# Loading the last expert's down-projection weights in four pieces and starting its product piece by piece

A Trainium2 kernel in raw Bass, reviewed for correctness before it was run.

## The reference

~~~python
import math
import jax, jax.numpy as jnp
from jax import lax
import numpy as np
D_MODEL = 1024
BATCH = 1
SEQ = 512
DEPTH = 1
DEC_BATCH = 8
DEC_SEQ = 1
PAST_LEN = 512
PAGE_SIZE = 128
H_DIFF = 4
DH_DIFF = 64
H_DSA = 8
DH_DSA = 64
H_IDX = 8
DH_IDX = 64
TOPK_MAX = 256
N_GROUPS = 4
EXPERTS_PER_GROUP = 8
N_EXPERTS = N_GROUPS * EXPERTS_PER_GROUP
D_EXPERT = 512
TOP_K_EXPERTS = 2
ROPE_THETA = 10000.0
EPS = 1e-6
Q_BLOCK = 128
DSA_Q_BLOCK = 64
W_DIFF = H_DIFF * 2 * DH_DIFF
W_DSA = H_DSA * DH_DSA
W_IDX_Q = H_IDX * DH_IDX
SPLIT_SIZES = (W_DIFF, W_DIFF, W_DIFF, W_DSA, W_DSA, W_DSA, W_IDX_Q, DH_IDX, H_IDX, D_MODEL, D_MODEL)
P_TOTAL = 3 * W_DIFF + 3 * W_DSA + W_IDX_Q + DH_IDX + H_IDX + 2 * D_MODEL
kernel_name = 'diffattn_dsa_hiermoe_step'
def rmsnorm(x, g):
    xf = x.astype(jnp.float32)
    y = xf * lax.rsqrt(jnp.mean(xf * xf, axis=-1, keepdims=True) + EPS)
    return (y * g.astype(jnp.float32)).astype(x.dtype)
def rope(x, pos):
    half = x.shape[-1] // 2
    inv_freq = jnp.power(ROPE_THETA, -jnp.arange(half, dtype=jnp.float32) / half)
    ang = pos.astype(jnp.float32)[:, None] * inv_freq[None, :]
    cos = jnp.cos(ang)[:, None, :]
    sin = jnp.sin(ang)[:, None, :]
    xf = x.astype(jnp.float32)
    x1, x2 = xf[..., :half], xf[..., half:]
    return jnp.concatenate([x1 * cos - x2 * sin, x2 * cos + x1 * sin], axis=-1).astype(x.dtype)
def to_blocks(a, block):
    b, t = a.shape[:2]
    return jnp.moveaxis(a.reshape((b, t // block, block) + a.shape[2:]), 1, 0)
def from_blocks(a):
    a = jnp.moveaxis(a, 0, 1)
    return a.reshape((a.shape[0], a.shape[1] * a.shape[2]) + a.shape[3:])
def gather_pages(cache, page_table):
    g = cache[page_table]
    return g.reshape((g.shape[0], g.shape[1] * g.shape[2]) + g.shape[3:])
def diff_attention(q, k, v, q_pos, lam):
    s = jnp.einsum('bqhcd,bkhcd->bhcqk', q, k).astype(jnp.float32) * (DH_DIFF ** -0.5)
    causal = jnp.arange(k.shape[1])[None, :] <= q_pos[:, None]
    p = jax.nn.softmax(jnp.where(causal, s, -jnp.inf), axis=-1)
    a = p[:, :, 0] - lam * p[:, :, 1]
    return jnp.einsum('bhqk,bkhe->bqhe', a.astype(v.dtype), v)
def dsa_attention(q, k, v, q_idx, k_idx, w_idx, q_pos, k_sel):
    causal = jnp.arange(k.shape[1])[None, :] <= q_pos[:, None]
    dots = jnp.einsum('bqhd,bkd->bqhk', q_idx, k_idx).astype(jnp.float32) * (DH_IDX ** -0.5)
    score = jnp.einsum('bqhk,bqh->bqk', jax.nn.relu(dots), w_idx.astype(jnp.float32))
    score = jnp.where(causal[None], score, -jnp.inf)
    _, idx = lax.top_k(score, k_sel)
    valid = idx <= q_pos[None, :, None]
    k_g = jax.vmap(lambda rows, ii: rows[ii])(k, idx)
    v_g = jax.vmap(lambda rows, ii: rows[ii])(v, idx)
    s = jnp.einsum('bqhd,bqkhd->bhqk', q, k_g).astype(jnp.float32) * (DH_DSA ** -0.5)
    p = jax.nn.softmax(jnp.where(valid[:, None], s, -jnp.inf), axis=-1)
    return jnp.einsum('bhqk,bqkhd->bqhd', p.astype(v.dtype), v_g)
def token_mixing(x, pos, past, lam_init, k_sel, q_block, dsa_block,
                 g_mix, w_in, g_q_diff, g_k_diff, lam_q1, lam_k1, lam_q2, lam_k2, g_subln,
                 g_q_dsa, g_k_dsa, w_o_diff, w_o_dsa, w_out):
    b, t, _ = x.shape
    h = rmsnorm(x, g_mix)
    proj = h @ w_in
    points = np.cumsum(SPLIT_SIZES)[:-1].tolist()
    (q_d, k_d, v_d, q_s, k_s, v_s, q_i, k_i, w_i, gt_d, gt_s) = jnp.split(proj, points, axis=-1)
    q_d = rope(rmsnorm(q_d.reshape(b, t, 2 * H_DIFF, DH_DIFF), g_q_diff), pos).reshape(b, t, H_DIFF, 2, DH_DIFF)
    k_d = rope(rmsnorm(k_d.reshape(b, t, 2 * H_DIFF, DH_DIFF), g_k_diff), pos).reshape(b, t, H_DIFF, 2, DH_DIFF)
    v_d = v_d.reshape(b, t, H_DIFF, 2 * DH_DIFF)
    q_s = rope(rmsnorm(q_s.reshape(b, t, H_DSA, DH_DSA), g_q_dsa), pos)
    k_s = rope(rmsnorm(k_s.reshape(b, t, H_DSA, DH_DSA), g_k_dsa), pos)
    v_s = v_s.reshape(b, t, H_DSA, DH_DSA)
    q_i = rope(q_i.reshape(b, t, H_IDX, DH_IDX), pos)
    k_i = rope(k_i[:, :, None, :], pos)[:, :, 0]
    w_i = w_i * (H_IDX ** -0.5)
    rows = (k_d, v_d, k_s, v_s, k_i)
    if past is None:
        kd_all, vd_all, ks_all, vs_all, ki_all = rows
    else:
        kd_all = jnp.concatenate([past[0], k_d.astype(past[0].dtype)], axis=1)
        vd_all = jnp.concatenate([past[1], v_d.astype(past[1].dtype)], axis=1)
        ks_all = jnp.concatenate([past[2], k_s.astype(past[2].dtype)], axis=1)
        vs_all = jnp.concatenate([past[3], v_s.astype(past[3].dtype)], axis=1)
        ki_all = jnp.concatenate([past[4], k_i.astype(past[4].dtype)], axis=1)
    f32 = jnp.float32
    lam = (jnp.exp(jnp.sum(lam_q1.astype(f32) * lam_k1.astype(f32)))
           - jnp.exp(jnp.sum(lam_q2.astype(f32) * lam_k2.astype(f32))) + lam_init)
    if q_block is None:
        o_d = diff_attention(q_d, kd_all, vd_all, pos, lam)
        o_s = dsa_attention(q_s, ks_all, vs_all, q_i, ki_all, w_i, pos, k_sel)
    else:
        o_d = from_blocks(lax.map(
            lambda a: diff_attention(a[0], kd_all, vd_all, a[1], lam),
            (to_blocks(q_d, q_block), pos.reshape(-1, q_block))))
        o_s = from_blocks(lax.map(
            lambda a: dsa_attention(a[0], ks_all, vs_all, a[1], ki_all, a[2], a[3], k_sel),
            (to_blocks(q_s, dsa_block), to_blocks(q_i, dsa_block), to_blocks(w_i, dsa_block),
             pos.reshape(-1, dsa_block))))
    o_d = rmsnorm(o_d, g_subln) * (1.0 - lam_init)
    y_d = o_d.reshape(b, t, W_DIFF) @ w_o_diff
    y_s = o_s.reshape(b, t, W_DSA) @ w_o_dsa
    merged = jax.nn.sigmoid(gt_d) * y_d + jax.nn.sigmoid(gt_s) * y_s
    return x + merged @ w_out, rows
def hier_moe(x, g_ffn, w_group, w_router, w_gate, w_up, w_down):
    b, t, d = x.shape
    h = rmsnorm(x, g_ffn).reshape(b * t, d)
    g_logits = jnp.dot(h, w_group).astype(jnp.float32)
    g_prob = jax.nn.softmax(g_logits, axis=-1)
    g_sel = jnp.argmax(g_logits, axis=-1)
    g_w = jnp.take_along_axis(g_prob, g_sel[:, None], axis=-1)
    e_logits = jnp.dot(h, w_router).astype(jnp.float32).reshape(-1, N_GROUPS, EXPERTS_PER_GROUP)
    e_in_group = jnp.take_along_axis(e_logits, g_sel[:, None, None], axis=1)[:, 0]
    top_val, top_idx = lax.top_k(e_in_group, TOP_K_EXPERTS)
    top_w = jax.nn.softmax(top_val, axis=-1) * g_w
    expert_id = g_sel[:, None] * EXPERTS_PER_GROUP + top_idx
    combine = jnp.einsum('nk,nke->en', top_w,
                         jax.nn.one_hot(expert_id, N_EXPERTS, dtype=jnp.float32)).astype(h.dtype)
    def add_expert(acc, params):
        wg, wu, wd, c = params
        act = jax.nn.silu(h @ wg) * (h @ wu)
        return acc + (act @ wd) * c[:, None], None
    out, _ = lax.scan(add_expert, jnp.zeros_like(h), (w_gate, w_up, w_down, combine))
    return out.reshape(b, t, d)
def setup_inputs(seed: int = 0) -> dict:
    key = jax.random.key(seed)
    ks = jax.random.split(key, 32)
    n_pages = PAST_LEN // PAGE_SIZE
    n_used = DEC_BATCH * n_pages
    n_pool = n_used + max(1, n_used // 4)
    page_table = jax.random.permutation(ks[0], n_pool)[:n_used].reshape(DEC_BATCH, n_pages).astype(jnp.int32)
    def normal(k, shape, scale=1.0):
        return scale * jax.random.normal(k, shape, jnp.float32)
    def gain(k, shape):
        return 1.0 + 0.02 * jax.random.normal(k, shape, jnp.float32)
    return {
        'x_prompt': normal(ks[1], (BATCH, SEQ, D_MODEL)),
        'x_sample': normal(ks[2], (DEC_BATCH, DEC_SEQ, D_MODEL)),
        'cache_diff_k': normal(ks[3], (DEPTH, n_pool, PAGE_SIZE, H_DIFF, 2, DH_DIFF)),
        'cache_diff_v': normal(ks[4], (DEPTH, n_pool, PAGE_SIZE, H_DIFF, 2 * DH_DIFF)),
        'cache_dsa_k': normal(ks[5], (DEPTH, n_pool, PAGE_SIZE, H_DSA, DH_DSA)),
        'cache_dsa_v': normal(ks[6], (DEPTH, n_pool, PAGE_SIZE, H_DSA, DH_DSA)),
        'cache_idx_k': normal(ks[7], (DEPTH, n_pool, PAGE_SIZE, DH_IDX)),
        'page_table': page_table,
        'g_mix': gain(ks[8], (DEPTH, D_MODEL)),
        'w_in': normal(ks[9], (DEPTH, D_MODEL, P_TOTAL), D_MODEL ** -0.5),
        'g_q_diff': gain(ks[10], (DEPTH, DH_DIFF)),
        'g_k_diff': gain(ks[11], (DEPTH, DH_DIFF)),
        'lam_q1': normal(ks[12], (DEPTH, DH_DIFF), 0.1),
        'lam_k1': normal(ks[13], (DEPTH, DH_DIFF), 0.1),
        'lam_q2': normal(ks[14], (DEPTH, DH_DIFF), 0.1),
        'lam_k2': normal(ks[15], (DEPTH, DH_DIFF), 0.1),
        'g_subln': gain(ks[16], (DEPTH, 2 * DH_DIFF)),
        'g_q_dsa': gain(ks[17], (DEPTH, DH_DSA)),
        'g_k_dsa': gain(ks[18], (DEPTH, DH_DSA)),
        'w_o_diff': normal(ks[19], (DEPTH, W_DIFF, D_MODEL), W_DIFF ** -0.5),
        'w_o_dsa': normal(ks[20], (DEPTH, W_DSA, D_MODEL), W_DSA ** -0.5),
        'w_out': normal(ks[21], (DEPTH, D_MODEL, D_MODEL), D_MODEL ** -0.5),
        'g_ffn': gain(ks[22], (DEPTH, D_MODEL)),
        'w_group': normal(ks[23], (DEPTH, D_MODEL, N_GROUPS), D_MODEL ** -0.5),
        'w_router': normal(ks[24], (DEPTH, D_MODEL, N_EXPERTS), D_MODEL ** -0.5),
        'w_gate': normal(ks[25], (DEPTH, N_EXPERTS, D_MODEL, D_EXPERT), D_MODEL ** -0.5),
        'w_up': normal(ks[26], (DEPTH, N_EXPERTS, D_MODEL, D_EXPERT), D_MODEL ** -0.5),
        'w_down': normal(ks[27], (DEPTH, N_EXPERTS, D_EXPERT, D_MODEL), D_EXPERT ** -0.5),
    }
def reference(x_prompt, x_sample, cache_diff_k, cache_diff_v, cache_dsa_k, cache_dsa_v, cache_idx_k,
              page_table, g_mix, w_in, g_q_diff, g_k_diff, lam_q1, lam_k1, lam_q2, lam_k2, g_subln,
              g_q_dsa, g_k_dsa, w_o_diff, w_o_dsa, w_out, g_ffn, w_group, w_router, w_gate, w_up, w_down):
    seq = x_prompt.shape[1]
    dec_seq = x_sample.shape[1]
    past_len = page_table.shape[1] * cache_diff_k.shape[2]
    pos_p = jnp.arange(seq, dtype=jnp.int32)
    pos_s = past_len + jnp.arange(dec_seq, dtype=jnp.int32)
    k_sel_p = min(TOPK_MAX, seq // 4)
    k_sel_s = min(TOPK_MAX, (past_len + dec_seq) // 4)
    y_p, y_s = x_prompt, x_sample
    rows_p, rows_s = [], []
    for l in range(DEPTH):
        lam_init = 0.8 - 0.6 * math.exp(-0.3 * l)
        mix_params = (g_mix[l], w_in[l], g_q_diff[l], g_k_diff[l], lam_q1[l], lam_k1[l], lam_q2[l], lam_k2[l],
                      g_subln[l], g_q_dsa[l], g_k_dsa[l], w_o_diff[l], w_o_dsa[l], w_out[l])
        moe_params = (g_ffn[l], w_group[l], w_router[l], w_gate[l], w_up[l], w_down[l])
        past = (gather_pages(cache_diff_k[l], page_table), gather_pages(cache_diff_v[l], page_table),
                gather_pages(cache_dsa_k[l], page_table), gather_pages(cache_dsa_v[l], page_table),
                gather_pages(cache_idx_k[l], page_table))
        y_p, r_p = token_mixing(y_p, pos_p, None, lam_init, k_sel_p, Q_BLOCK, DSA_Q_BLOCK, *mix_params)
        y_p = y_p + hier_moe(y_p, *moe_params)
        y_s, r_s = token_mixing(y_s, pos_s, past, lam_init, k_sel_s, None, None, *mix_params)
        y_s = y_s + hier_moe(y_s, *moe_params)
        rows_p.append(r_p)
        rows_s.append(r_s)
    new_diff_k_p = jnp.stack([r[0] for r in rows_p])
    new_diff_v_p = jnp.stack([r[1] for r in rows_p])
    new_dsa_k_p = jnp.stack([r[2] for r in rows_p])
    new_dsa_v_p = jnp.stack([r[3] for r in rows_p])
    new_idx_k_p = jnp.stack([r[4] for r in rows_p])
    new_diff_k_s = jnp.stack([r[0] for r in rows_s])
    new_diff_v_s = jnp.stack([r[1] for r in rows_s])
    new_dsa_k_s = jnp.stack([r[2] for r in rows_s])
    new_dsa_v_s = jnp.stack([r[3] for r in rows_s])
    new_idx_k_s = jnp.stack([r[4] for r in rows_s])
    return (y_p, y_s, new_diff_k_p, new_diff_v_p, new_dsa_k_p, new_dsa_v_p, new_idx_k_p,
            new_diff_k_s, new_diff_v_s, new_dsa_k_s, new_dsa_v_s, new_idx_k_s)
_drawn_inputs = setup_inputs
def setup_inputs(seed=0):
    import zlib
    import numpy as np
    out = dict(_drawn_inputs(seed))
    spreads = {}
    factors = {'g_k_diff': 2.704, 'lam_q2': 20.354, 'g_q_dsa': 8.0, 'g_k_dsa': 2.853, 'g_subln': 3.162}
    for name, (base, spread) in spreads.items():
        noise = np.random.default_rng([zlib.crc32(name.encode()), seed]).standard_normal(out[name].shape)
        drawn = base * np.exp(spread * noise) if base else spread * noise
        out[name] = __import__('jax').numpy.asarray(drawn.astype(out[name].dtype))
    for name, factor in factors.items():
        out[name] = (out[name] * factor).astype(out[name].dtype)
    return out
~~~

## The kernel before

This version passed the check below.

Parts that the change does not touch are left out, as marked.

~~~python
import concourse.bass as bass
from concourse import mybir
from contextlib import ExitStack
import numpy as np
F32, I32 = mybir.dt.float32, mybir.dt.int32
ALU = mybir.AluOpType
ACT = mybir.ActivationFunctionType
AX = mybir.AxisListType
D = 1024
KD = D // 128
SEQ, NS = 512, 8
NT = SEQ // 128
TILES = NT + 1
TOK = SEQ + NS
ROWS = [128] * NT + [NS]
H, DH = 8, 64
W = H * DH
NB = W // 128
PAGE, NPAGE = 128, 4
PAST = PAGE * NPAGE
TOPK = 128
P_TOTAL = 7 * W + DH + H + 2 * D
OFF = dict(qd=0, kd=W, vd=2 * W, qs=3 * W, ks=4 * W, vs=5 * W, qi=6 * W, kw=7 * W,
           gd=7 * W + DH + H, gs=7 * W + DH + H + D)
NG, EG = 4, 8
NE = NG * EG
DE = 512
CAP = 64
NX = 2 * TOK // CAP
NBLK = NE + NX
NO_ROW = 65536.0
DEPTH = 3
EPS = 1e-6
LAM_INIT = 0.2
MASKED, TAKEN = -2.0e38, -3.0e38
C_ID, C_LT, C_ONE, C_CM = 0, 128, 256, 384
C_E, C_ET, C_HM, C_IOTA, C_TOK, C_THR, C_MH, C_PAR = 896, 960, 968, 976, 1040, 1045, 1061, 1069
C_DH, C_DB, C_SB, C_END = 1070, 1074, 1082, 1086
# ... lines 39 to 75 left out
ORDER = ["qi", "kw", "ks", "qs", "vs", "kd", "qd", "vd"]
UNITS = [(k, i) for k in ORDER for i in range(TILES)]
NORMED = ("ks", "qs", "kd", "qd")
TURNED = ("qi", "kw") + NORMED
STORED = ("kw", "ks", "kd", "vs", "vd")
WIDTH = {k: W for k in ORDER} | {"kw": DH + H}
NEXT_COLUMNS = [(OFF[k], WIDTH[k]) for k in ORDER] + [(OFF["gd"], W), (OFF["gd"] + W, W)]
# ... lines 83 to 102 left out
def normalise_inputs(nc, io, s):
    with ExitStack() as ctx:
        sq = ctx.enter_context(nc.sbuf_tensor("n_sq", [128, D], F32))
        ms = ctx.enter_context(nc.sbuf_tensor("n_ms", [128, TILES], F32))
        rs = ctx.enter_context(nc.sbuf_tensor("n_rs", [128, TILES], F32))
        xn = ctx.enter_context(nc.sbuf_tensor("n_xn", [128, 2, D], F32))
        tp = ctx.enter_context(nc.psum_tensor("n_tp", [128, 2, 4, 128], F32))
        sem = lambda n: s.first_sems.append(nc.alloc_semaphore("n_" + n)) or s.first_sems[-1]
# ... lines 111 to 171 left out
IDX_FROM = 12
IDX_STEPS = [(t, h) for t in range(1, NT) for h in range(H)]
TK_ROUNDS = TOPK // 8
KEPT_PAGES = 3
PAIRS = NS // 2
def project(nc, io, s):
    U = len(UNITS)
    with ExitStack() as ctx:
        sb = lambda n, sh, dt=F32: ctx.enter_context(nc.sbuf_tensor("p_" + n, sh, dt))
        ps = lambda n, sh: ctx.enter_context(nc.psum_tensor("p_" + n, sh, F32))
        sem = lambda n: s.next_sems.append(nc.alloc_semaphore("p_" + n)) or s.next_sems[-1]
# ... lines 183 to 196 left out
        relu_s = sb("relu_s", [64, PAST + 1])
        wcol, wtmp, ew = sb("wcol", [64, 1]), sb("wtmp", [64, H]), sb("ew", [64, NS])
        z = [ps(f"z{n}", [128, W]) for n in range(3)]
        tp = [ps(f"tp{n}", [128, W]) for n in range(2)]
# ... lines 201 to 213 left out
        SAMPLE_AT = IDX_FROM
        X_SAMPLE = PAIRS + 3
# ... lines 216 to 270 left out
        def _(pe):
            nt = ne = 0
            def turn(u):
                nonlocal nt
                if u < 0 or not is_turned(UNITS[u]):
                    return
                k, i = UNITS[u]
# ... lines 278 to 298 left out
            for u in range(U + 2):
# ... lines 300 to 342 left out
                if u == SAMPLE_AT + 1:
                    pe.wait_ge(samp, 3)
                    bank = take_bank()
                    nc.tensor.matmul(bank[0:NS, :], ew[:], relu_s[:, 0:PAST], start=True, stop=True).then_inc(x_ready, 1)
                    bank = take_bank()
                    nc.tensor.matmul(bank[0:NS, 0:1], ew[:], relu_s[:, PAST:PAST + 1], start=True, stop=True).then_inc(x_ready, 1)
        @block.scalar
        def _(act):
            ns = nt = nx = nz = 0
            for u in range(U + 2):
# ... lines 353 to 371 left out
                if v >= 0 and is_turned(UNITS[v]):
# ... lines 373 to 383 left out
                    else:
                        dst = (qiT if k == "qi" else s.T[k])[:, :, 128 * i:128 * i + p]
                        ins = nc.scalar.copy(dst, bank[:, 0:NB * p].rearrange("f (j t) -> f j t", j=NB))
                    if not (k == "qi" and i == NT):
                        ins.then_inc(turn_out, 1)
                    else:
# ... lines 390 to 428 left out
        def _(dve):
# ... lines 430 to 508 left out
            for u in range(U):
# ... lines 510 to 537 left out
                if u == SAMPLE_AT:
# ... lines 539 to 541 left out
                    link(nc.vector.tensor_reduce(wcol[:], wtmp[:], AX.X, ALU.add))
                    link(nc.vector.tensor_scalar(ew[:], s.c[0:64, C_ET:C_HM], wcol[:], None, ALU.mult))
                    dve.sem_inc(samp, 1)
                    dve.sem_inc(x_free, 1)
# ... lines 546 to 557 left out
KQV = dict(d=("qd", "kd", "vd"), s=("qs", "ks", "vs"))
A_UNITS = [(t, kind, h) for t in range(NT) for kind in "ds" for h in range(H)]
JOBS = [(t, kind, h if kind == "s" else h // 2, n) for n, (t, kind, h) in enumerate(A_UNITS) if kind == "s" or h % 2]
JOB_OF = {n: next(q for q, j in enumerate(JOBS) if j[3] >= n) for n in range(len(A_UNITS))}
LAG = 3
STEPS = len(A_UNITS) + LAG + 1
PASSES = [(k, c) for k in range(2) for c in range(2)]
GATES = [(q, i) for q in range(len(PASSES)) for i in range(TILES)]
GATE_PARTS = [(u, j) for u, (q, i) in enumerate(GATES) for j in range(KD if i < NT else 1)]
GATE_FROM, GATE_RATE = 1, 2
# ... lines 568 to 570 left out
GATE_DONE = [next(n for n in range(STEPS + 1) if (u, KD - 1 if i < NT else 0) in gate_parts(n)) for u, (q, i) in enumerate(GATES)]
SQUARES_OF_TILE = [max(n for n, (t, kind, h) in enumerate(A_UNITS) if (t, kind) == (tile, "d")) for tile in range(NT)]
KEYS = [(k, b, n) for k in "ds" for b in range(NS) for n in range(NPAGE)]
KEY_FROM, KEY_PLACES = 3, 4
CACHE = dict(kd="cache_diff_k", ks="cache_dsa_k", vd="cache_diff_v", vs="cache_dsa_v")
def attend_prompt(nc, io, s):
    UN, JN = len(A_UNITS), len(JOBS)
    with ExitStack() as ctx:
        sb = lambda n, sh, dt=F32: ctx.enter_context(nc.sbuf_tensor("a_" + n, sh, dt))
        ps = lambda n, sh: ctx.enter_context(nc.psum_tensor("a_" + n, sh, F32))
        sem = lambda n: ctx.enter_context(nc.semaphore("a_" + n))
# ... lines 582 to 587 left out
        S = [ps(f"S{n}", [128, W]) for n in range(2)]
        T = [ps(f"T{n}", [128, W]) for n in range(2)]
        O = [ps(f"O{n}", [128, W]) for n in range(2)]
        G = [ps(f"G{n}", [128, W]) for n in range(2)]
# ... lines 592 to 861 left out
SLOTS_A = len(PASSES) * NT
RING = 3
PRODUCTS = [(q, i) for q in range(2) for i in range(NT)] + [(q, i) for i in range(NT) for q in range(2, 4)]
PRODUCTS += [(q, NT) for q in range(4)]
PLACES = 8
VALUES_AT = {}
# ... lines 868 to 870 left out
SOFTMAX_AT = {1: "d", 6: "s"}
OD_AT = 7
PAGES = [(c, b, n) for _sl in range(SLOTS_A) for c, bs in (VALUES_AT.get(_sl, ("", [])),) for b in bs for n in range(NPAGE)]
OUT_TILES = [0, 1, NT, 2, 3]
HW = DE // 2
EXTRA_AT = 2
EXPERT_WEIGHTS = ("w_gate", "w_up", "w_down")
def load_expert(eng, io, s, e, n):
    eng.dma_start(s.ew[n][e % DEPTH], s.expert(io[EXPERT_WEIGHTS[n]], e, n)).then_inc(s.ew_in[n][e % DEPTH], 16)
def merge(nc, io, s):
    R = NS * H
    with ExitStack() as ctx:
        sb = lambda n, sh, dt=F32: ctx.enter_context(nc.sbuf_tensor("g_" + n, sh, dt))
        ps = lambda n, sh: ctx.enter_context(nc.psum_tensor("g_" + n, sh, F32))
        sem = lambda n: ctx.enter_context(nc.semaphore("g_" + n))
# ... lines 886 to 890 left out
        B = [ps(f"B{n}", [128, W]) for n in range(2)]
# ... lines 892 to 902 left out
        S = [S0, P]
# ... lines 904 to 936 left out
        def _(sp):
# ... lines 938 to 949 left out
            for e in range(2):
                for n in range(3):
                    load_expert(sp, io, s, e, n)
            sp.wait_ge(turned, 2 * TILES)
            load_expert(sp, io, s, 2, 0)
            sp.wait_ge(summed, 2 * TILES - 1)
            load_expert(sp, io, s, 2, 1)
            sp.wait_ge(summed, 2 * TILES)
            load_expert(sp, io, s, 2, 2)
        @block.gpsimd
        def _(pool):
# ... lines 961 to 1270 left out
        def _(dve):
# ... lines 1272 to 1365 left out
            def decide(i):
# ... lines 1367 to 1369 left out
                LG = ring[2][0:p, 64 * (a % 2):64 * (a % 2) + NG]
                LE = ring[2][0:p, 64 * (a % 2) + NG:64 * (a % 2) + NG + NE]
# ... lines 1372 to 1389 left out
            def place(i):
                a, p = order(i), ROWS[i]
                oh, rank = s.oh[0:p, i], s.rank[0:p, i]
                dve.wait_ge(ranked, a + 1)
                if a:
                    dve.wait_ge(tabled, a)
                RK = ring[2][0:p, 128 + 32 * (a % 2):160 + 32 * (a % 2)]
                link(v.tensor_tensor(prank[0:p], bcast(RK, 2, 1), oh, ALU.mult))
                link(v.tensor_reduce(rank, prank[0:p], AX.X, ALU.add))
                v.tensor_tensor(Rk[0:p, :, 0, :], bcast(iota(CAP)[0:p], 2, 1), bcast(rank, CAP, 2), ALU.is_equal)
                v.tensor_scalar(Wk[0:p, 0], oh, s.c[0:p, C_TOK + i:C_TOK + i + 1], None, ALU.mult).then_inc(tab_in, 1)
            def share(i):
                a, p = order(i), ROWS[i]
                oh, rank, wt = s.oh[0:p, i], s.rank[0:p, i], s.wt[0:p, i]
                v.tensor_tensor(Rk[0:p, :, 1, :], bcast(iota(CAP)[0:p], 2, 1), bcast(rank, CAP, 2), ALU.is_equal)
                dve.wait_ge(weighed, 2 * a + 2)
                link(v.tensor_scalar(gden[0:p], dl[0:p], 1.0, gs[0:p], ALU.add, ALU.mult))
                link(v.reciprocal(wt[:, 0:1], gden[0:p]))
                link(v.tensor_tensor(wt[:, 1:2], wt[:, 0:1], dl[0:p], ALU.mult))
                for k in range(2):
                    last = v.tensor_scalar(Wk[0:p, 1, k], oh[:, k, :], wt[:, k:k + 1], None, ALU.mult)
                last.then_inc(shares_in, 1)
                link(v.tensor_tensor(s.Cpre[0:p], s.Cpre[0:p], C[0:p], ALU.add))
            dve.wait_ge(sel_up, 1)
            link(v.tensor_copy(selb[:, 0:PAST], P[0:R, :]))
            link(v.tensor_copy(selb[:, PAST:PAST + 1], O[0:R, 0:1]))
            dve.sem_inc(sel_read, 1)
            for i, k in enumerate("ds"):
                link(v.tensor_tensor(prod[0:NS, :], s.row["q" + k], s.row["k" + k], ALU.mult))
                link(v.tensor_reduce(nk[:, i, :], prod[0:NS, :].rearrange("p (h d) -> p h d", h=H), AX.X, ALU.add))
            dve.sem_inc(nk_ready, 1)
            link(v.memset(s.oh[:], 0.0))
            link(v.memset(s.rank[:], 0.0))
            link(v.memset(s.wt[:], 0.0))
            link(v.memset(s.Cpre[:], 0.0))
            jb = lambda ap: ap.rearrange("p (j b) -> p j b", j=NB)
            for sl in range(SLOTS_A):
                if sl - 1 in SOFTMAX_AT:
                    largest(SOFTMAX_AT[sl - 1])
                if sl == OD_AT:
                    own_heads(0)
                if sl == OD_AT + 1:
                    dve.wait_ge(ext_ready, 1)
                    link(v.tensor_copy(od[:], S0[:, 0:NB * NS]))
                    v.tensor_tensor(oq[:], od[:], od[:], ALU.mult).then_inc(oq_ready, 1)
                if sl == OD_AT + 3:
                    dve.wait_ge(o_sum, 1)
                    v.tensor_scalar(orr[:], S0[:, 64:64 + NB * NS], 1.0 / (2 * DH), EPS, ALU.mult, ALU.add).then_inc(orr_ready, 1)
                    own_heads(1)
                if sl == OD_AT + 4:
                    dve.wait_ge(o_rs, 1)
                    link(v.tensor_scalar(orr[:], orx[:], s.gsub[:], None, ALU.mult))
                    v.tensor_tensor(s.oT["d"][:, :, SEQ:TOK], jb(od[:]), jb(orr[:]), ALU.mult).then_inc(oT_ready, 1)
                    samples_out(0, S0[:, 128:144])
                if sl == SLOTS_A - 3:
                    own_heads(2)
                if sl == SLOTS_A - 1:
                    samples_out(1, O[:, 0:16])
                if sl - 1 in SOFTMAX_AT:
                    weigh(SOFTMAX_AT[sl - 1])
                merge_tile(sl)
                if sl == 1:
                    dve.wait_ge(nk_up, 1)
                    link(v.tensor_tensor(nkh[:], O[0:R, 16:32].rearrange("r (c h) -> r c h", c=2), bcast(s.c[0:R, C_HM:C_IOTA], 2, 1), ALU.mult))
                    link(v.tensor_reduce(snew[:], nkh[:], AX.X, ALU.add))
                    dve.sem_inc(nk_read, 1)
                if sl - 1 in SOFTMAX_AT:
                    weights_turned(SOFTMAX_AT[sl - 1])
            branches()
            add_x(0, 0)
            fold_gain()
            add_x(0, 1)
            add_x(1, 0)
            decide(0)
            add_x(1, 1)
            place(0)
            share(0)
            add_x(NT, 0)
            add_x(NT, 1)
            decide(1)
            add_x(2, 0)
            place(1)
            share(1)
            decide(NT)
            add_x(2, 1)
            place(NT)
            share(NT)
            decide(2)
            add_x(3, 0)
            place(2)
            share(2)
            add_x(3, 1)
            decide(3)
            place(3)
            dve.wait_ge(tabled, TILES)
            link(v.tensor_scalar(unfilled, TBt[0:CAP, :], 0.0, NO_ROW, ALU.is_equal, ALU.mult))
            v.scalar_tensor_tensor(s.table[:, 0:NE], TBt[0:CAP, :], -1.0, unfilled, ALU.add, ALU.add).then_inc(table_ready, 1)
            link(v.tensor_scalar(early, TBt[0:CAP, :], 1.0 + SEQ, NO_ROW, ALU.is_lt, ALU.mult))
            link(v.scalar_tensor_tensor(s.to_s[:, 0:NE], TBt[0:CAP, :], -1.0 - SEQ, early, ALU.add, ALU.add))
            share(3)
            dve.wait_ge(tabled, TILES + 1)
            v.tensor_copy(s.share[:, 0:NE], TBw)
def experts(nc, io, s):
    with ExitStack() as ctx:
        sb = lambda n, sh, dt=F32: ctx.enter_context(nc.sbuf_tensor("e_" + n, sh, dt))
        ps = lambda n, sh: ctx.enter_context(nc.psum_tensor("e_" + n, sh, F32))
        sem = lambda n: ctx.enter_context(nc.semaphore("e_" + n))
        idx = sb("idx", [CAP, 2], I32)
        xg = s.xg
        xT = sb("xT", [128, 2, KD, CAP])
        sig, den, a = sb("sig", [128, HW]), sb("den", [128, HW]), sb("a", [128, HW])
        aT = sb("aT", [128, 2, 128])
        y = [sb(f"y{n}", [CAP, D]) for n in range(2)]
        TX, AT = ps("TX", [128, KD, CAP]), s.bankO[:, 0:256].rearrange("p (f t) -> p f t", f=2)
        CT, TB = s.bankO[:, 320:320 + NE], s.bankO[:, 352:352 + 2 * NX]
        spare = s.x[:].rearrange("p t d -> p (t d)")
        M = 2 * TILES
        cnt, xe, Xi, Xex = (spare[:, NE * n:NE * n + NE] for n in range(4))
        X, slot, few, blk, rl = (spare[:, 128 + 10 * n:138 + 10 * n] for n in range(5))
        eid = spare[:, 180:180 + NX + 1]
        unfilled, early = spare[0:CAP, 200:200 + NX], spare[0:CAP, 216:216 + NX]
        cmp = spare[:, 256:256 + NE * NX].rearrange("p (a b) -> p a b", a=NE)
        cmpe = spare[:, 768:768 + NE * NX].rearrange("p (b e) -> p b e", b=NX)
        big = spare[:, 1280:1280 + M * NE].rearrange("p (m e) -> p m e", m=M)
        cmpb = spare[:, 1600:1600 + M * NX].rearrange("p (m b) -> p m b", m=M)
        Bk = spare[:, 1760:1760 + M * NX].rearrange("p (m b) -> p m b", m=M)
        Wk = spare[:, 1920:1920 + 2 * M * NX].rearrange("p (m x b) -> p m x b", m=M, x=2)
        Rk = spare[:, 2240:2240 + M * 2 * CAP].rearrange("p (m c) -> p m c", m=M)
        G, U, Y = ([ps(f"{k}{n}", [128, w]) for n in range(2)] for k, w in (("G", W), ("U", W), ("Y", W)))
        (x_turned, xT_out, g_done, u_done, gated, chain, a_ready, a_turned, aT_out, d_done, y_out, idx_ready, x_started, y_added, y_passed, counted, extra_chain, extra_in,
         extra_tabled, extra_ready, extra_counted) = map(sem, (
            "x_turned xT_out g_done u_done gated chain a_ready a_turned aT_out d_done y_out idx_ready x_started y_added y_passed counted extra_chain extra_in "
            "extra_tabled extra_ready extra_counted").split())
        xg_in = s.xg_in
        block = ctx.enter_context(nc.Block())
        own = lambda ap, h: ap.rearrange("p (q f) -> p q f", f=4)[:, :, 2 * h:2 * h + 2]
        pair = lambda ap: ap.rearrange("p (q f) -> p q f", f=2)
        every = lambda ap, f: ap.rearrange("p (q f) -> p f q", f=2)[:, f, :]
        uses = lambda j: len(range(j, NE, DEPTH))
        def turn_rows(j):
            for b in range(KD):
                last = nc.tensor.transpose(TX[:, b, :], xg[j][:, 128 * b:128 * b + 128], s.ident[0:CAP, 0:CAP])
            return last
        def up_product(bank, j, n, r):
            for b in range(KD):
                for h in range(2):
                    last = nc.tensor.matmul(pair(bank[CAP * h:CAP * h + CAP, 0:HW]), xT[:, j, b, :], own(s.ew[n][r][:, b, :], h),
                                            start=b == 0, stop=b == KD - 1)
            return last
        def turn_hidden():
            for f in range(2):
                last = nc.tensor.transpose(AT[:, f, :], every(a[:], f), s.ident[:])
            return last
        def down_product(bank, r):
            for b in range(4):
                for h in range(2):
                    last = nc.tensor.matmul(bank[CAP * h:CAP * h + CAP, :], aT[:, b % 2, CAP * (b // 2):CAP * (b // 2) + CAP],
                                            s.ew[2][r][:, b, W * h:W * h + W], start=b == 0, stop=b == 3)
            return last
        def extra_blocks(eng):
            eng.wait_ge(extra_counted, 1)
            return eng.value_load(s.ctl[0:1, NX:NX + 1], min_val=0, max_val=NX)
        def extra(eng, step, n=None):
            n = extra_blocks(eng) if n is None else n
            with eng.If(n > 0):
                eng.wait_ge(extra_ready, 1)
                with eng.Fori(0, n) as b:
                    step(eng, b)
                eng.nop()
            eng.nop()
        @block.sync
        def _(sp):
            for e in range(DEPTH, NE):
                for n, done in enumerate((g_done, u_done, d_done)):
                    sp.wait_ge(done, e - DEPTH + 1)
                    load_expert(sp, io, s, e, n)
            def step(sp, b):
                e = sp.value_load(s.ctl[0:1, bass.ds(b, 1)], min_val=0, max_val=NE - 1)
                sp.wait_ge(y_out, b + NE)
                for n, wt in enumerate(EXPERT_WEIGHTS):
                    sp.dma_start(s.ew[n][0], s.expert(io[wt], e, n)).then_inc(s.ew_in[n][0], 16)
                sp.nop()
            extra(sp, step)
            sp.wait_ge(y_added, 32 * NE)
        @block.tensor
        def _(pe):
            def rows(e):
                pe.wait_ge(xg_in[e % 2], 16 * (e // 2 + 1))
                if e:
                    pe.wait_ge(xT_out, e)
                turn_rows(e % 2).then_inc(x_turned, 1)
            nc.tensor.matmul(CT, s.c[:, C_ONE:C_CM], s.Cpre[:], start=True, stop=True, skip_group_check=True).then_inc(counted, 1)
            rows(0)
            for e in range(NE):
                r, j = e % DEPTH, e % 2
                if e == EXTRA_AT + 3:
                    pe.wait_ge(extra_in, 1)
                    for m in range(M):
                        p = ROWS[m // 2]
                        last = nc.tensor.matmul(TB, Rk[0:p, m, :], Wk[0:p, m].rearrange("p x b -> p (x b)"), start=m == 0, stop=m == M - 1,
                                                skip_group_check=True)
                    last.then_inc(extra_tabled, 1)
                pe.wait_ge(xT_out, e + 1)
                if e >= 2:
                    pe.wait_ge(a_ready, e - 1)
                pe.wait_ge(s.ew_in[0][r], 16 * (e // DEPTH + 1))
                up_product(G[j], j, 0, r).then_inc(g_done, 1)
                pe.wait_ge(s.ew_in[1][r], 16 * (e // DEPTH + 1))
                up_product(U[j], j, 1, r).then_inc(u_done, 1)
                if e + 1 < NE:
                    rows(e + 1)
                pe.wait_ge(a_ready, e + 1)
                if e:
                    pe.wait_ge(aT_out, e)
                turn_hidden().then_inc(a_turned, 1)
                pe.wait_ge(aT_out, e + 1)
                pe.wait_ge(s.ew_in[2][r], 16 * (e // DEPTH + 1))
                if e >= 2:
                    pe.wait_ge(y_out, e - 1)
                down_product(Y[j], r).then_inc(d_done, 1)
            def step(pe, b):
                pe.wait_ge(xg_in[0], b * 16 + NE * 8 + 16)
                pe.wait_ge(y_out, b + NE)
                pe.sem_inc(x_started, 1)
                turn_rows(0).then_inc(x_turned, 1)
                pe.wait_ge(xT_out, b + NE + 1)
                pe.wait_ge(s.ew_in[0][0], b * 16 + uses(0) * 16 + 16)
                up_product(G[0], 0, 0, 0).then_inc(g_done, 1)
                pe.wait_ge(s.ew_in[1][0], b * 16 + uses(0) * 16 + 16)
                up_product(U[0], 0, 1, 0).then_inc(u_done, 1)
                pe.wait_ge(a_ready, b + NE + 1)
                turn_hidden().then_inc(a_turned, 1)
                pe.wait_ge(aT_out, b + NE + 1)
                pe.wait_ge(s.ew_in[2][0], b * 16 + uses(0) * 16 + 16)
                down_product(Y[0], 0).then_inc(d_done, 1)
                pe.nop()
            extra(pe, step)
        @block.scalar
        def _(act):
            for e in range(NE):
                j = e % 2
                act.wait_ge(g_done, e + 1)
                if e:
                    act.wait_ge(a_ready, e)
                nc.scalar.activation(sig[:], G[j][:, 0:HW], ACT.Sigmoid).then_inc(gated, 1)
                act.wait_ge(d_done, e + 1)
                if e >= 2:
                    act.wait_ge(y_added, 32 * (e - 1))
                for h in range(2):
                    last = nc.scalar.activation(y[j][:, W * h:W * h + W], Y[j][CAP * h:CAP * h + CAP, :], ACT.Copy,
                                                scale=s.share[CAP * h:CAP * h + CAP, e:e + 1])
                last.then_inc(y_out, 1)
            def step(act, b):
                act.wait_ge(g_done, b + NE + 1)
                nc.scalar.activation(sig[:], G[0][:, 0:HW], ACT.Sigmoid).then_inc(gated, 1)
                act.wait_ge(d_done, b + NE + 1)
                act.wait_ge(y_added, b * 32 + NE * 32)
                for h in range(2):
                    last = nc.scalar.activation(y[0][:, W * h:W * h + W], Y[0][CAP * h:CAP * h + CAP, :], ACT.Copy,
                                                scale=s.share[CAP * h:CAP * h + CAP, bass.ds(b + NE, 1)])
                last.then_inc(y_out, 1)
                act.nop()
            extra(act, step)
        @block.vector
        def _(dve):
            v = nc.vector
            def spread(e):
                dve.wait_ge(x_turned, e + 1)
                if e >= 2:
                    dve.wait_ge(u_done, e - 1)
                v.tensor_tensor(xT[:, e % 2], TX[:], bcast(s.gffn[:], CAP, 2), ALU.mult).then_inc(xT_out, 1)
            link = Chain(dve, extra_chain)
            iota = lambda n: s.c[:, C_IOTA:C_IOTA + n]
            oh, rank = s.oh[:].rearrange("p t k e -> p (t k) e"), s.rank[:].rearrange("p t k -> p (t k)")
            wt = s.wt[:].rearrange("p t k -> p (t k)")
            def blocks_of_experts():
                dve.wait_ge(s.x_stored, 16 * TILES)
                dve.wait_ge(counted, 1)
                link(v.tensor_copy(cnt, CT))
                link(v.tensor_tensor(cmp, bcast(cnt, NX, 2), bcast(s.c[:, C_THR:C_MH], NE, 1), ALU.is_gt))
                link(v.tensor_reduce(xe, cmp, AX.X, ALU.add))
                link(v.tensor_tensor_scan(Xi, s.c[:, C_ONE:C_ONE + NE], xe, 0.0, ALU.mult, ALU.add))
                link(v.tensor_tensor(Xex, Xi, xe, ALU.subtract))
                link(v.tensor_tensor(cmpe, bcast(Xi, NX, 1), bcast(iota(NX), NE, 2), ALU.is_le))
                link(v.tensor_reduce(eid[:, 0:NX], cmpe, AX.X, ALU.add))
                link(v.tensor_scalar(eid[:, 0:NX], eid[:, 0:NX], float(NE - 1), None, ALU.min))
                link(v.tensor_copy(eid[:, NX:NX + 1], Xi[:, NE - 1:NE]))
                v.tensor_copy(s.ctl[:], eid[0:1, :]).then_inc(extra_counted, 1)
            def slots_of_blocks():
                link(v.tensor_tensor(big, oh, bcast(Xex, M, 1), ALU.mult))
                link(v.tensor_reduce(X, big, AX.X, ALU.add))
                link(v.tensor_scalar(X, X, -1.0, float(CAP), ALU.add, ALU.mult))
                link(v.tensor_tensor(slot, X, rank, ALU.add))
                link(v.tensor_scalar(few, rank, float(CAP), -1.0e6, ALU.is_lt, ALU.mult))
                link(v.tensor_tensor(slot, slot, few, ALU.add))
                link(v.tensor_tensor(cmpb, bcast(slot, NX, 2), bcast(s.c[:, C_THR:C_MH], M, 1), ALU.is_ge))
                link(v.tensor_reduce(blk, cmpb, AX.X, ALU.add))
                link(v.tensor_scalar(rl, blk, -float(CAP), None, ALU.mult))
                link(v.tensor_tensor(rl, rl, slot, ALU.add))
            def tables_of_blocks():
                for h in range(2):
                    v.tensor_tensor(Rk[:, :, CAP * h:CAP * h + CAP], bcast(iota(CAP), M, 1), bcast(rl, CAP, 2), ALU.is_equal)
                link(v.tensor_tensor(Bk, bcast(iota(NX), M, 1), bcast(blk, NX, 2), ALU.is_equal))
                for k in range(2):
                    own = lambda ap: ap.rearrange("p (t k) b -> p t k b", k=2)[:, :, k]
                    v.tensor_tensor(own(Wk[:, :, 0, :]), own(Bk), bcast(s.c[:, C_TOK:C_THR], NX, 2), ALU.mult)
                v.tensor_tensor(Wk[:, :, 1, :], Bk, bcast(wt, NX, 2), ALU.mult).then_inc(extra_in, 1)
            def tables_out():
                dve.wait_ge(extra_tabled, 1)
                link(v.tensor_scalar(unfilled, TB[0:CAP, 0:NX], 0.0, NO_ROW, ALU.is_equal, ALU.mult))
                link(v.scalar_tensor_tensor(s.table[:, NE:NBLK], TB[0:CAP, 0:NX], -1.0, unfilled, ALU.add, ALU.add))
                link(v.tensor_scalar(early, TB[0:CAP, 0:NX], 1.0 + SEQ, NO_ROW, ALU.is_lt, ALU.mult))
                link(v.scalar_tensor_tensor(s.to_s[:, NE:NBLK], TB[0:CAP, 0:NX], -1.0 - SEQ, early, ALU.add, ALU.add))
                v.tensor_copy(s.share[:, NE:NBLK], TB[:, NX:2 * NX]).then_inc(extra_ready, 1)
            spread(0)
            for e in range(NE):
                j = e % 2
                if e == EXTRA_AT:
                    blocks_of_experts()
                if e == EXTRA_AT + 1:
                    slots_of_blocks()
                if e == EXTRA_AT + 2:
                    tables_of_blocks()
                if e == EXTRA_AT + 4:
                    tables_out()
                dve.wait_ge(gated, e + 1)
                v.tensor_tensor(den[:], sig[:], G[j][:, 0:HW], ALU.mult).then_inc(chain, 1)
                dve.wait_ge(chain, e + 1)
                dve.wait_ge(u_done, e + 1)
                if e:
                    dve.wait_ge(a_turned, e)
                v.tensor_tensor(a[:], den[:], U[j][:, 0:HW], ALU.mult).then_inc(a_ready, 1)
                dve.wait_ge(a_turned, e + 1)
                if e:
                    dve.wait_ge(d_done, e)
                v.tensor_copy(aT[:], AT[:]).then_inc(aT_out, 1)
                if e + 1 < NE:
                    spread(e + 1)
            def step(dve, b):
                dve.wait_ge(x_turned, b + NE + 1)
                v.tensor_tensor(xT[:, 0], TX[:], bcast(s.gffn[:], CAP, 2), ALU.mult).then_inc(xT_out, 1)
                dve.wait_ge(gated, b + NE + 1)
                v.tensor_tensor(den[:], sig[:], G[0][:, 0:HW], ALU.mult).then_inc(chain, 1)
                dve.wait_ge(chain, b + NE + 1)
                dve.wait_ge(u_done, b + NE + 1)
                v.tensor_tensor(a[:], den[:], U[0][:, 0:HW], ALU.mult).then_inc(a_ready, 1)
                dve.wait_ge(a_turned, b + NE + 1)
                v.tensor_copy(aT[:], AT[:]).then_inc(aT_out, 1)
                dve.nop()
            extra(dve, step)
        @block.gpsimd
        def _(pool):
            pool.wait_ge(s.h_stored, 16 * TILES)
            for n in range(2):
                gather_rows(nc, s, n, s.table[:, n:n + 1])
            pool.wait_ge(s.x_stored, 16 * TILES)
            def add_rows(n, rows, to_s):
                nc.gpsimd.indirect_dma_start(out=io["y_p"], out_offset=bass.IndirectOffsetOnAxis(ap=rows, axis=0),
                                             in_=y[n][:], in_offset=None, bounds_check=SEQ - 1, oob_is_err=False,
                                             compute_op=ALU.add).then_inc(y_added, 16)
                nc.gpsimd.indirect_dma_start(out=io["y_s"], out_offset=bass.IndirectOffsetOnAxis(ap=to_s, axis=0),
                                             in_=y[n][:], in_offset=None, bounds_check=NS - 1, oob_is_err=False,
                                             compute_op=ALU.add).then_inc(y_added, 16)
            for e in range(NE + 1):
                if e + 2 < NE:
                    pool.wait_ge(x_turned, e + 1)
                    gather_rows(nc, s, e % 2, s.table[:, e + 2:e + 3])
                if e == NE:
                    n_extra = extra_blocks(pool)
                if e:
# ... lines 1760 to 1780 left out
def step_kernel(nc, io):
# ... lines 1782 to 1784 left out
    s.rows = nc.dram_tensor("token_rows", (TOK, D), F32, kind="Internal").ap()
    s.gate_rows = nc.dram_tensor("gate_rows", (4 * NT, 128, W), F32, kind="Internal").ap()
    s.queries = {k: nc.dram_tensor("queries_" + k, (NS, W), F32, kind="Internal").ap() for k in "ds"}
    s.expert = lambda ap, e, n: ap[0, e].rearrange("(p j) c -> p j c", j=KD if n < 2 else 4)
    def tensors(stack, prefix):
        return lambda n, sh, dt=F32: stack.enter_context(nc.sbuf_tensor(prefix + n, sh, dt))
    with ExitStack() as top:
        sb = tensors(top, "k_")
        sem = lambda n: top.enter_context(nc.semaphore(n))
# ... lines 1794 to 1813 left out
        with ExitStack() as att:
# ... lines 1815 to 1827 left out
            s.side = top.enter_context(nc.sbuf_tensor("k_side", [128, 8 * W], F32, side="right"))
# ... lines 1829 to 1844 left out
        s.bankO = top.enter_context(nc.psum_tensor("x_O", [128, W], F32))
# ... lines 1846 to 1848 left out
        flat = lambda ap: ap.rearrange("p j c -> p (j c)")
        s.ew = [[s.w[:, 0], up(s.oTs[:].rearrange("p k j t -> p (k j t)")[:, 0:KD * DE]), up(flat(s.merged[:]))],
                [s.w[:, 1], up(s.side[:]), s.w_out[:, 0]],
                [down(flat(s.xT[:])[:, 0:4 * D]), down(flat(s.page[:])), down(flat(s.w_out[:, 1]))]]
        s.ew_in = [[sem(f"ew_in{n}{j}") for j in range(DEPTH)] for n in range(3)]
        s.xg_in = [sem(f"xg_in{n}") for n in range(2)]
        s.x_stored, s.h_stored = sem("x_stored"), sem("h_stored")
        merge(nc, io, s)
        experts(nc, io, s)
INPUTS = ["x_prompt", "x_sample", "cache_diff_k", "cache_diff_v", "cache_dsa_k", "cache_dsa_v", "cache_idx_k", "page_table", "g_mix",
          "w_in", "g_q_diff", "g_k_diff", "lam_q1", "lam_k1", "lam_q2", "lam_k2", "g_subln", "g_q_dsa", "g_k_dsa", "w_o_diff",
          "w_o_dsa", "w_out", "g_ffn", "w_group", "w_router", "w_gate", "w_up", "w_down"]
KEPT = [("kd", W, (4, 2, DH)), ("vd", W, (4, 2 * DH)), ("ks", W, (H, DH)), ("vs", W, (H, DH)), ("ki", DH, (DH,))]
OUTPUTS = ([("y_p", (SEQ, D), (1, SEQ, D)), ("y_s", (NS, D), (NS, 1, D))]
           + [(f"new_{n}_p", (SEQ, w), (1, 1, SEQ, *sh)) for n, w, sh in KEPT]
           + [(f"new_{n}_s", (NS, w), (1, NS, 1, *sh)) for n, w, sh in KEPT])
def kernel(**inputs):
# ... lines 1866 to 1871 left out
    io = {n[3:]: nc.dram_tensor(n, a.shape, mybir.dt.from_np(a.dtype), kind="ExternalInput").ap() for n, a in arrays.items()}
    for name, shape, _ in OUTPUTS:
        io[name] = nc.dram_tensor("out_" + name, shape, F32, kind="ExternalOutput").ap()
# ... lines 1875 to 1878 left out
~~~

## The change

The tail of the expert loop waits for the whole `w_down` block of expert 31 before its down product can begin. The change splits that load into four DMAs, one per contraction block `b`. `down_product` then waits for each block just before the matmuls that read it, so the first matmuls overlap the rest of the transfer. Experts 0 to 30 and the extra-block loop keep their single load and single wait.

~~~diff
--- before.py
+++ after.py
@@ -1539,14 +1539,21 @@
         def turn_hidden():
             for f in range(2):
                 last = nc.tensor.transpose(AT[:, f, :], every(a[:], f), s.ident[:])
             return last
-        def down_product(bank, r):
+        def down_product(bank, r, arrivals=()):
             for b in range(4):
+                if arrivals:
+                    nc.tensor.wait_ge(*arrivals[b])
                 for h in range(2):
                     last = nc.tensor.matmul(bank[CAP * h:CAP * h + CAP, :], aT[:, b % 2, CAP * (b // 2):CAP * (b // 2) + CAP],
                                             s.ew[2][r][:, b, W * h:W * h + W], start=b == 0, stop=b == 3)
             return last
+        LAST_IN = s.ew_in[2][(NE - 1) % DEPTH]
+        LAST_ARRIVALS = [(LAST_IN, 16 * ((NE - 1) // DEPTH + b + 1)) for b in range(4)]
+        def last_in_pieces(sp):
+            for b in range(4):
+                sp.dma_start(s.ew[2][(NE - 1) % DEPTH][:, b:b + 1, :], s.expert(io["w_down"], NE - 1, 2)[:, b:b + 1, :]).then_inc(LAST_IN, 16)
         def extra_blocks(eng):
             eng.wait_ge(extra_counted, 1)
             return eng.value_load(s.ctl[0:1, NX:NX + 1], min_val=0, max_val=NX)
         def extra(eng, step, n=None):
@@ -1561,9 +1568,12 @@
         def _(sp):
             for e in range(DEPTH, NE):
                 for n, done in enumerate((g_done, u_done, d_done)):
                     sp.wait_ge(done, e - DEPTH + 1)
-                    load_expert(sp, io, s, e, n)
+                    if (e, n) == (NE - 1, 2):
+                        last_in_pieces(sp)
+                    else:
+                        load_expert(sp, io, s, e, n)
             def step(sp, b):
                 e = sp.value_load(s.ctl[0:1, bass.ds(b, 1)], min_val=0, max_val=NE - 1)
                 sp.wait_ge(y_out, b + NE)
                 for n, wt in enumerate(EXPERT_WEIGHTS):
@@ -1602,12 +1612,14 @@
                 if e:
                     pe.wait_ge(aT_out, e)
                 turn_hidden().then_inc(a_turned, 1)
                 pe.wait_ge(aT_out, e + 1)
-                pe.wait_ge(s.ew_in[2][r], 16 * (e // DEPTH + 1))
+                arrivals = LAST_ARRIVALS if e == NE - 1 else ()
+                if not arrivals:
+                    pe.wait_ge(s.ew_in[2][r], 16 * (e // DEPTH + 1))
                 if e >= 2:
                     pe.wait_ge(y_out, e - 1)
-                down_product(Y[j], r).then_inc(d_done, 1)
+                down_product(Y[j], r, arrivals).then_inc(d_done, 1)
             def step(pe, b):
                 pe.wait_ge(xg_in[0], b * 16 + NE * 8 + 16)
                 pe.wait_ge(y_out, b + NE)
                 pe.sem_inc(x_started, 1)
~~~

## The check

The check is the build for the chip, then a run in the instruction-level simulator with its race detector on. The run must end, and the outputs must be finite and agree with the reference within bounds. The ways it can end:

A. it passes
B. a data race: two accesses to the same memory (SBUF, PSUM or DRAM) that nothing orders, a PSUM bank conflict among them
C. a semaphore race: a wait that different increments can meet, or an increment or clear that is not ordered with a wait and can change what the wait sees
D. deadlock or hang: instructions wait on each other for ever, whether the build finds the cycle, the simulator stops, or the run times out
E. NaN or inf turns up in an output or on the way
F. wrong values: finite, but they differ from the reference by more than the check allows
G. a read of memory that was never written or still holds another tile's data, or an access out of bounds
H. the build refuses the kernel: no space, an operand or instruction that the hardware rules do not allow, or a check of the builder such as low-precision accumulation
I. the chip stops the program with an error

## The review, before the run

**Constants.** `NE = 32` and `DEPTH = 3`, so the last expert is 31, its slot is 31 % 3 = 1, and 31 // 3 = 10. `LAST_IN` is therefore `s.ew_in[2][1]`. Slot 1 serves experts 1, 4, …, 28 first, which is ten loads and 160 increments. The four pieces raise it to 176, 192, 208 and 224, and `LAST_ARRIVALS` holds exactly those values. The totals match, so nothing waits for a count that never comes.

**Slot reuse.** Before the pieces, SP runs `sp.wait_ge(done, e - DEPTH + 1)` with `d_done` >= 29. Expert 28's down product has then finished reading slot 1. PE had also waited for 160 before that product, so the earlier increments are ordered before the new DMAs. Safe.

**Extra blocks.** `step` uses only `s.ew[n][0]` and `s.ew_in[n][0]`, with `uses(0) * 16` as base. Slot 1's additional 48 increments do not disturb it. Safe.

**Shapes and indices.** `s.expert(..., 2)` is `(p j) c -> p j c` with j=4, and both sides are cut with `[:, b:b + 1, :]`. The matmul reads `s.ew[2][r][:, b, ...]` with the same b. All four blocks are written, with no overlap. Safe.

**PE side.** `nc.tensor.wait_ge(*arrivals[b])` sits on the same queue as `pe`. Waits between accumulating matmuls leave `start=b == 0, stop=b == 3` unchanged. Bank `Y[1]` is still guarded by `pe.wait_ge(y_out, e - 1)`, and `aT` by `aT_out`. Safe.

**Order of the four arrivals (least trust).** `last_in_pieces` issues four DMAs back to back on the SP queue:

`...then_inc(LAST_IN, 16)`

All four share one semaphore, and nothing waits between them. PE then waits at intermediate values, first 176.

The value 176 means "160 plus sixteen more increments". It does not say that the sixteen came from piece 0. A DMA's 16 is the sum of separate +1 updates from up to 16 engines that finish independently. The Trainium skill, "DMA: Bandwidth & Descriptors", warns of this case: with two DMAs in flight on one semaphore, the later one's early completions can fill the count of the earlier one. It also says that completion is not FIFO per issuing engine.

For example, 12 engines may have finished piece 0 while four of them have also finished piece 1. The count is 160 + 12 + 4 = 176. The wait passes while the partitions of piece 0 served by the other four engines are still stale. The same holds at 192 and 208. Only 224 is sound, because it needs every increment.

The visible parts of the old kernel avoid this. `s.ew_in` has one semaphore for each weight and slot. `s.xg_in` has two, and the next gather on one is issued only after `x_turned` shows that the previous arrival was consumed. In the visible parts, `s.x_stored` and `s.h_stored` are waited for only at their full totals, `16 * TILES`. The new code is the only visible place where a partial count must identify one of several outstanding DMAs.

A detector that asks which increments can satisfy a wait should report the 176 wait. The same missing order could instead be reported as a data race between the DMA write of `[:, b]` and the matmul's read. If the detector treats one queue's DMAs as completing in order, the version passes with correct values.

**Numerics.** The accumulation order and operands are unchanged. Only a premature read could alter values, and an in-order simulation would not show it.

**Remedy.** Give each of the four pieces its own semaphore, or wait once for 224.

Chances: A 14%, B 10%, C 71%, D 1%, E 0.5%, F 1%, G 1%, H 1%, I 0.5%.

Forecast: C.

## The result

The version failed with a semaphore race.

~~~text
SemaphoreRace: PE (I-9596) waits for semaphore $127 ew_in21 >= 176, which can be met by SP (I-7591) (incremented it to 176) and also by SP (I-7594) (incremented it to 224): on hardware the wait may pass after either.
~~~

## The repair

A later version passed the same check. Against the failing version:

~~~diff
--- before.py
+++ after.py
@@ -1542,23 +1542,23 @@
             return last
         def down_product(bank, r, arrivals=()):
             for b in range(4):
                 if arrivals:
                     nc.tensor.wait_ge(*arrivals[b])
                 for h in range(2):
                     last = nc.tensor.matmul(bank[CAP * h:CAP * h + CAP, :], aT[:, b % 2, CAP * (b // 2):CAP * (b // 2) + CAP],
                                             s.ew[2][r][:, b, W * h:W * h + W], start=b == 0, stop=b == 3)
             return last
-        LAST_IN = s.ew_in[2][(NE - 1) % DEPTH]
-        LAST_ARRIVALS = [(LAST_IN, 16 * ((NE - 1) // DEPTH + b + 1)) for b in range(4)]
+        last_in = [sem(f"last_in{b}") for b in range(4)]
+        LAST_ARRIVALS = [(last_in[b], 16) for b in range(4)]
         def last_in_pieces(sp):
             for b in range(4):
-                sp.dma_start(s.ew[2][(NE - 1) % DEPTH][:, b:b + 1, :], s.expert(io["w_down"], NE - 1, 2)[:, b:b + 1, :]).then_inc(LAST_IN, 16)
+                sp.dma_start(s.ew[2][(NE - 1) % DEPTH][:, b:b + 1, :], s.expert(io["w_down"], NE - 1, 2)[:, b:b + 1, :]).then_inc(last_in[b], 16)
         def extra_blocks(eng):
             eng.wait_ge(extra_counted, 1)
             return eng.value_load(s.ctl[0:1, NX:NX + 1], min_val=0, max_val=NX)
         def extra(eng, step, n=None):
             n = extra_blocks(eng) if n is None else n
             with eng.If(n > 0):
                 eng.wait_ge(extra_ready, 1)
                 with eng.Fori(0, n) as b:
                     step(eng, b)
~~~

## Why

The fault is that four DMAs add to one semaphore while PE reads its partial counts as the names of single DMAs. The lines are these:

`LAST_ARRIVALS = [(LAST_IN, 16 * ((NE - 1) // DEPTH + b + 1)) for b in range(4)]`

and, in `last_in_pieces`, four `sp.dma_start(...)` calls that each end in `.then_inc(LAST_IN, 16)`.

The message names `ew_in21`, which is `s.ew_in[2][1]`: the `w_down` semaphore of slot 31 % 3 = 1. Experts 1, 4, …, 28 used that slot before, which is ten loads and a count of 160. The four pieces carry it to 176, 192, 208 and 224. PE waits for those four values in turn, each just before the matmuls of one `b`.

Before the change, 176 was a sound value. One load for expert 31 was outstanding, and 176 was its full total. After the change the same 176 is the first of four steps. `sp.wait_ge(done, e - DEPTH + 1)` holds back the first piece until expert 28's product is done. No wait then separates the pieces from one another.

The tool names SP I-7591, which incremented the semaphore to 176, and SP I-7594, which incremented it to 224. These values belong to the first and the fourth piece. The two figures appear to come from the order in which the simulator counted them. The report treats the pieces as unordered: were the fourth piece's sixteen increments to come first, they would take 160 to 176 and release the wait for block 0. A mixture, in which some engines are a piece ahead of others, does the same: 12 increments of piece 0 and 4 of piece 1 also make 176. The Trainium skill page on DMA states that completion is not FIFO per issuing engine, and that a later DMA's early completions can fill the count meant for an earlier one.

The repair gives each piece its own semaphore:

`last_in = [sem(f"last_in{b}") for b in range(4)]`

It then makes the waits `(last_in[b], 16)` and the increments `.then_inc(last_in[b], 16)`. Each semaphore now has one DMA and one wait, and 16 is that DMA's full increment. No other instruction can meet the wait. This is a cure and not only a silencing of the check, because the count now proves that block `b` has landed. The later version passed the same check.

`ew_in21` now stops at 160, which expert 28's product still waits for, and nothing waits for more. The extra blocks use slot 0 only, so their counts are untouched.

The rest of the change survives the repair as it was: the split into `[:, b:b + 1, :]`, the `arrivals` loop in `down_product`, the branch in the sync block and the skipped wait in the PE loop. None of it was the fault. A single wait for 224 on the old semaphore should also be sound, but would give up the overlap; that is not run.

The evidence does not settle why the report pairs 176 with the increment to 224 and not with 192 or 208. Nor does it show whether the waits for 192 and 208 would have been reported too; by the same argument they are just as weak. The wait for 224 is sound, since it needs every increment. No output values of the failing version are shown.

## On a chip

Yes, it could do harm: PE may start a block while part of its partitions still hold what slot 1 held before, the `w_down` block of expert 28, and expert 31's contribution to `y_p` or `y_s` would then be wrong with no error. This rests on the Trainium skill page on DMA, which reports stale reads on trn2 from two in-flight DMAs sharing a semaphore, and on the code; this kernel was not run on a chip.

## The review in hindsight

The review forecast C and named the right wait. The step that decided it was to ask what 176 means: "It does not say that the sixteen came from piece 0." It had first counted ten earlier loads to 160, and so saw that the totals match and that the fault lies in the partial values. Its first remedy is the one the later version used.

One sentence claims too much: "The new code is the only visible place where a partial count must identify one of several outstanding DMAs." `act.wait_ge(y_added, 32 * (e - 1))` also waits for a running count, and `add_rows` raises `y_added` by 16 twice per expert. What keeps the next expert's pair from filling that count lies in lines left out, so the claim could not be closed from what is printed. The forecast did not depend on it, and the kernel before the change passed with that wait.

## What to carry to other kernels

When one DMA is split into several, look again at every wait on its semaphore: a value that was a full total may now be a partial count. With several DMAs in flight on one semaphore and no wait that separates them from one another, a count below the total of all of them should not be read as the arrival of any particular one. To consume the pieces one by one, give each piece its own semaphore and wait for its full 16, on top of whatever that semaphore has already counted. Matching totals show that there are enough increments for the wait, not which transfer met it.
